# A change to a kernel

A Trainium2 kernel in Tile for eight cores. Each change is traced through the code before it is run; then its result is given, and at the end why.

## The inputs

From the reference program:

~~~python
D_MODEL = 1024
BATCH = 1
SEQ = 1024
DEPTH = 1
HEAD_DIM = D_MODEL // 16
CONV_HEADS = 6
POOL_GROUPS = 4
SGU_HEADS = 6
CONV_W = CONV_HEADS * HEAD_DIM
POOL_W = POOL_GROUPS * HEAD_DIM
SGU_W = SGU_HEADS * HEAD_DIM
D_MIX = CONV_W + POOL_W + SGU_W
D_IN = 3 * CONV_W + POOL_W + 2 * SGU_W
CONV_K = 3
POOL_WINDOWS = (2, 4, 8, 16)
CHUNK = 128
N_EXPERTS = 32
N_GROUPS = 4
EXPERTS_PER_GROUP = N_EXPERTS // N_GROUPS
TOP_K = 2
D_FF = D_MODEL // 2
ROW_BLOCK = 128
ADA_CHUNKS = 6
DEEPNORM_ALPHA = (2 * DEPTH) ** 0.25
DEEPNORM_BETA = (8 * DEPTH) ** -0.25
LN_EPS = 1e-5
kernel_name = "hybrid_conv_pool_sgu_grouped_moe_deepnorm"
_drawn_inputs = setup_float32
def setup_float32(seed: int = 0) -> dict:
    key = jax.random.key(0)
    ks = jax.random.split(key, 24)
    f32 = jnp.float32
    nrm = lambda k, shape, sc: jax.random.normal(k, shape, f32) * sc
    L, D = DEPTH, D_MODEL
    return {
        "x": nrm(ks[0], (BATCH, SEQ, D), 1.0),
        "c": nrm(ks[1], (BATCH, D), 1.0),
        "w_ada": nrm(ks[2], (L, D, ADA_CHUNKS * D), 0.5 * D ** -0.5),
        "b_ada": nrm(ks[3], (L, ADA_CHUNKS * D), 0.01),
        "w_in": nrm(ks[4], (L, D, D_IN), D ** -0.5),
        "conv_w": nrm(ks[5], (L, CONV_K, CONV_W), CONV_K ** -0.5),
        "conv_b": nrm(ks[6], (L, CONV_W), 0.01),
        "pool_w": nrm(ks[7], (L, POOL_GROUPS, HEAD_DIM, HEAD_DIM), HEAD_DIM ** -0.5),
        "pool_scale": 1.0 + nrm(ks[8], (L, POOL_W), 0.1),
        "sgu_ln_g": 1.0 + nrm(ks[9], (L, SGU_W), 0.01),
        "sgu_ln_b": nrm(ks[10], (L, SGU_W), 0.01),
        "sgu_w": nrm(ks[11], (L, SGU_HEADS, CHUNK, CHUNK), CHUNK ** -0.5),
        "sgu_b": 1.0 + nrm(ks[12], (L, SGU_HEADS, CHUNK), 0.01),
        "w_out": nrm(ks[13], (L, D_MIX, D), DEEPNORM_BETA * D_MIX ** -0.5),
        "ln1_g": 1.0 + nrm(ks[14], (L, D), 0.01),
        "ln1_b": nrm(ks[15], (L, D), 0.01),
        "w_router": nrm(ks[16], (D, N_EXPERTS), D ** -0.5),
        "b_router": nrm(ks[17], (N_EXPERTS,), 0.01),
        "w_gate": nrm(ks[18], (L, N_EXPERTS, D, D_FF), D ** -0.5),
        "w_up": nrm(ks[19], (L, N_EXPERTS, D, D_FF), D ** -0.5),
        "w_down": nrm(ks[20], (L, N_EXPERTS, D_FF, D), DEEPNORM_BETA * D_FF ** -0.5),
        "ln2_g": 1.0 + nrm(ks[21], (L, D), 0.01),
        "ln2_b": nrm(ks[22], (L, D), 0.01),
    }
def setup_float32(seed=0):
    import zlib
    import numpy as np
    out = dict(_drawn_inputs(seed))
    spreads = {}
    factors = {'b_ada': 3.76,
     'conv_b': 23.793,
     'pool_scale': 6.601,
     'sgu_ln_g': 23.529,
     'sgu_ln_b': 37.513,
     'sgu_b': 25.058,
     'ln1_g': 4.267,
     'ln1_b': 4.443,
     'b_router': 5.821,
     'ln2_g': 170.983,
     'ln2_b': 172.814}
    for name, (base, spread) in spreads.items():
        noise = np.random.default_rng([zlib.crc32(name.encode()), seed]).standard_normal(out[name].shape)
        drawn = base * np.exp(spread * noise) if base else spread * noise
        out[name] = __import__('jax').numpy.asarray(drawn.astype(out[name].dtype))
    for name, factor in factors.items():
        out[name] = (out[name] * factor).astype(out[name].dtype)
    return out
def setup_inputs():
    return {k: jnp.asarray(v).astype(jnp.bfloat16) for k, v in setup_float32(0).items()}
~~~

## The kernel

This version passes the check below. Parts that the changes do not touch are left out, as marked.

~~~python
import numpy as np
from concourse.libnrt import PhysicalAddress, get_dma_mask_from_physical, logical_to_physical_core_id
import concourse.bass as bass
from concourse import mybir
BF = mybir.dt.bfloat16
F16 = mybir.dt.float16
F32 = mybir.dt.float32
U32 = mybir.dt.uint32
I32 = mybir.dt.int32
ALU = mybir.AluOpType
ACTF = mybir.ActivationFunctionType
ALPHA = 2.0 ** 0.25
EPS = 1e-5
YS = 1.0 / 16
ALL = [list(range(8))]
# ... lines 16 to 24 left out
def kernel(tc, ins, outs):
    nc = tc.nc
    out = outs[0]
    V, S, G, PE, SP = nc.vector, nc.scalar, nc.gpsimd, nc.tensor, nc.sync
# ... lines 29 to 41 left out
    hd = nc.dram_tensor("hd", [1024, 1024], BF)
    yd = [nc.dram_tensor(f"yd{h}", [1152, 512], BF) for h in range(2)]
    pid = nc.partition_id()
    QB = 32
    SYNC = mybir.DependencyInfo(mybir.DependencyClass.Sync, mybir.DependencyReason.DATA)
    X = mybir.AxisListType.X
    with tc.sbuf_pool(name="wp", bufs=1) as wp, tc.sbuf_pool(name="cp", bufs=1) as cp:
        wall = wp.tile([128, 4, 12288], BF, name="wall")
# ... lines 50 to 52 left out
        idf = cp.tile([128, 128], F32, name="idf")
        idb = cp.tile([128, 128], BF, name="idb")
        tri = cp.tile([128, 128], BF, name="tri")
        trige = cp.tile([128, 128], BF, name="trige")
        onesb = cp.tile([128, 128], BF, name="onesb")
        onesf = cp.tile([128, 128], F32, name="onesf")
        iota1 = cp.tile([128, 128], BF, name="iota1")
# ... lines 60 to 64 left out
        pk = cp.tile([32, 128], BF, name="pk")
        pkaT = cp.tile([128, 16], F32, name="pkaT")
        pkT = cp.tile([128, 32], F32, name="pkT")
        xa = cp.tile([128, 1024], BF, name="xa")
        ada_all = cp.tile([128, 8, 6], F32, name="ada_all")
        adac = ada_all[:].rearrange("p a b -> p (a b)")
        A2 = cp.tile([128, 8], F32, name="A2")
        cols = cp.tile([128, 4, 8], BF, name="cols")
        B2 = cp.tile([128, 8], F32, name="B2")
        rbias = cp.tile([128, 32], F32, name="rbias")
        csb = cp.tile([128, 32], F32, name="csb")
        meta = cp.tile([128, 4], F32, name="meta")
        metaA = cp.tile([128, 8, 4], F32, name="metaA")
        lrow = [cp.tile([128, 1024], BF, name=f"lrow{i}") for i in range(4)]
        l1g, l1b, l2g, l2b = lrow
        g2bc = cp.tile([128, 1024], F32, name="g2bc")
        dmy = cp.tile([1, 8], F32, name="dmy")
        mp_cm = tc.sbuf_pool(name="mp", bufs=1)
        mp = mp_cm.__enter__()
        xhl = mp.tile([16, 1024], BF, name="xhl")
        wa = wall[:, 2, 0:6144].rearrange("p (k f) -> p k f", k=8)
# ... lines 86 to 88 left out
        wsn = mp.tile([128, 6, 128], BF, name="wsn")
        wsT = mp.tile([128, 6, 128], BF, name="wsT")
        pw = mp.tile([128, 2, 128], BF, name="pw")
# ... lines 92 to 94 left out
        wrf = mp.tile([128, 8, 32], BF, name="wrf")
        brr = mp.tile([1, 32], BF, name="brr")
        lnr = wall[0:1, 2, 6144:10240].rearrange("p (i f) -> p i f", i=4)
        wl = []
        def load(o, i, lag=3, after=None):
            d = SP.dma_start(out=o, in_=i)
            if after is not None:
                tc.add_manual_dep(d.ins, after.name, SYNC, reason="loads give way to an exchange")
            if len(wl) >= lag:
                tc.add_manual_dep(d.ins, wl[-lag].ins.name, SYNC, reason="load throttle")
            wl.append(d)
# ... lines 106 to 116 stand in the diff
            (tab[:], tab_d[bass.ds(pid, 1)].rearrange("o p f -> (o p) f")),
            (pk[0:8, :], ins["ln1_g"][0].rearrange("(r q) -> r q", q=128)),
            (pk[8:16, :], ins["ln1_b"][0].rearrange("(r q) -> r q", q=128)),
            (pk[16:25, :], ins["conv_w"][0].rearrange("k (r q) -> (k r) q", q=128)),
            (pk[25:28, :], ins["conv_b"][0].rearrange("(r q) -> r q", q=128)),
# ... lines 122 to 132 left out
        for c0, n in ((1792, 384), (1152, 256), (1408, 384), (384, 384), (768, 384), (0, 384)):
            for kh in range(2):
                ks = slice(4 * kh, 4 * kh + 4)
                dst = winA[:, ks, c0:c0 + n] if c0 < 1152 else winB[:, ks, c0 - 1152:c0 - 1152 + n]
# ... lines 137 to 142 left out
        for hf in range(2):
# ... lines 144 to 163 left out
        V.memset(mhalf[:], -0.5)
        dumpc = cp.tile([128, 1], F32, name="dumpc")
        i4 = cp.tile([128, 4], F32, name="i4")
        pcm = cp.tile([128, 1], F32, name="pcm")
        V.tensor_scalar(pcm[:], pcol[:], -128.0, None, ALU.add)
# ... lines 169 to 175 stand in the diff
            PE.transpose(pkps[:, 0:14], pka[0:14, :], idb[0:14, 0:14])
            V.tensor_copy(pkaT[:, 0:14], pkps[:, 0:14])
            csil = mp.tile([128, 8], F32, name="csil")
            c2 = mp.tile([128, 8, 2], BF, name="c2")
            S.activation(csil[:], pkaT[:, 0:8], ACTF.Silu)
            V.tensor_copy(c2[:, :, 0], csil[:])
# ... lines 182 to 190 stand in the diff
            V.tensor_add(ada_o[:], ada_t[:], adps[:, :, 1])
            with tc.collective(replica_groups=ALL, shared_outs=[ada_all[:]], sems=1, stream="a") as cc:
# ... lines 193 to 210 stand in the diff
                    return S.activation(t[:, k], xT[:, k, n0:144], ACTF.Identity, bias=adac[:, k:k + 1], scale=sc1[:, k:k + 1])
                return eng.tensor_scalar(t[:, k], xT[:, k, n0:144], sc1[:, k:k + 1], adac[:, k:k + 1], ALU.mult, ALU.add)
            for k, eng in enumerate((V, V, V, V, V, S, S, S)):
                hblk(eng, hT, k, 0)
            for k, eng in enumerate((V, V, V, S, S, S, G, G)):
                h_ins = hblk(eng, hf32, k, 16)
                if eng is S:
# ... lines 218 to 234 stand in the diff
                for k in range(8):
                    PE.matmul(dst, wcol(col, 128, k), hT[:, k, n0:n0 + n], start=(start and k == 0), stop=(stop and k == 7))
# ... lines 237 to 242 stand in the diff
            for k in range(8):
                PE.matmul(vps[:], hL[:, k], wcol(1792, 384, k), start=False, stop=(k == 7))
            pz = mp.tile([128, 2, 144], F32, name="pz")
            S.copy(pz[:], pps[:])
            vst = mp.tile([128, 6], F32, name="vst")
# ... lines 248 to 266 left out
            g1bc = mp.tile([128, 1024], F32, name="g1bc", tag="bigA")
            A2bc = mp.tile([128, 1024], F32, name="A2bc")
            B2bc = mp.tile([128, 1024], F32, name="B2bc")
            g1lo = mp.tile([128, 8], BF, name="g1lo")
            V.tensor_copy(cols[:, 0], adac[:, 16:24])
            V.tensor_sub(g1lo[:], adac[:, 16:24], cols[:, 0])
# ... lines 273 to 303 stand in the diff
            s8 = mp.tile([128, 144], F32, name="s8")
            s16 = mp.tile([128, 144], F32, name="s16")
            G.tensor_add(s2[:, :, 1:144], pz[:, :, 1:144], pz[:, :, 0:143])
            G.tensor_add(s4[:, :, 3:144], s2[:, :, 3:144], s2[:, :, 1:142])
            G.tensor_add(s8[:, 7:144], s4[:, 1, 7:144], s4[:, 1, 3:140])
# ... lines 309 to 311 left out
            G.tensor_scalar(plf[64:128, 0], s4[64:128, 0, 16:144], rcw[64:128, 0:1], None, ALU.mult)
            G.tensor_scalar(plf[0:64, 1], s8[0:64, 16:144], rcw[0:64, 1:2], None, ALU.mult)
            G.tensor_scalar(plf[64:128, 1], s16[64:128, 16:144], rcw[64:128, 1:2], None, ALU.mult)
            G.tensor_mul(plf[:, :, 0:16], plf[:, :, 0:16], cnt)
            plb = mp.tile([128, 2, 128], F16, name="plb")
# ... lines 317 to 338 stand in the diff
            cv = mp.tile([128, 3, 128], F32, name="cv", tag="vn")
            for b in range(3):
                w = lambda i: pkT[:, C_CW + 3 * i + b:C_CW + 3 * i + b + 1]
# ... lines 342 to 348 stand in the diff
                    PE.matmul(mps[:, b], onesb[0:1, :], sgb[:, h], start=True, stop=False)
                    PE.matmul(mps[:, b], vb[:, 128 * b:128 * b + 128], wsT[:, h], start=False, stop=False)
# ... lines 351 to 372 stand in the diff
                sl = slice(c0, c0 + n)
                for i, b in enumerate((5, 6, 7, 3, 4, 0, 1, 2)):
                    if b >= 5:
                        PE.matmul(ops_[:], yL[:, b - 5], wout[:, b, sl], start=(i == 0), stop=False)
                    PE.matmul(ops_[:], yT[:, b], wout[:, b, sl], start=False, stop=(i == 7))
                V.tensor_mul(r1[:, sl], ops_[:], g1bc[:, sl])
# ... lines 379 to 393 stand in the diff
            lgm = cp.tile([128, 32], F32, name="lgm")
            lg = cp.tile([128, 32], F32, name="lg")
            V.bn_aggr(ag1[:], st1[:].rearrange("p a b -> p (a b)"))
            G.tensor_scalar(rs1[:], ag1[:, 1:2], EPS, None, ALU.add)
# ... lines 398 to 448 stand in the diff
            gs = ep.tile([128, 8], F32, name="gs")
            V.memset(gs[:], -1.0)
            V.tensor_add(gs[:, 0:4], t8[:, :, 0], t8[:, :, 1])
            gm = ep.tile([128, 8], F32, name="gm")
            gi = ep.tile([128, 8], U32, name="gi")
# ... lines 454 to 469 left out
            V.reciprocal(sm[:], sm[:])
            V.tensor_scalar(meta[:, 2:4], tm[:, 0:2], sm[:], None, ALU.mult)
            with tc.collective(replica_groups=ALL, shared_outs=[metaA[:]], sems=1, stream="m") as cc:
                (recv,) = cc.sems
                inc = cc.remote_dma_broadcast_einops(metaA[:], meta[:], remote_sem=recv, repeat="R p f -> S p R f")
# ... lines 475 to 482 stand in the diff
            M = ep.tile([128, 8, 4], F32, name="M")
            Mb = ep.tile([128, 8, 4], BF, name="Mb")
            W = ep.tile([128, 8, 4], F32, name="W")
            bc4 = lambda i: metaA[:, :, i:i + 1].to_broadcast([128, 8, 4])
            V.tensor_tensor(a1[:], bc4(0), eb, ALU.is_equal)
            V.tensor_tensor(a2[:], bc4(1), eb, ALU.is_equal)
            V.tensor_add(Mb[:], a1[:], a2[:])
            V.tensor_copy(M[:], Mb[:])
            rkps = ps.tile([128, 8, 4], F32, name="rkps", tag="l")
# ... lines 492 to 520 stand in the diff
                    for m in range(2):
                        for f in range(2):
                            for k in range(8):
                                PE.matmul(gu[:, m, f], wslice(m * 4096 + k * 512 + (2 * fh + f) * 128, 128), XT[:, k], start=(k == 0), stop=(k == 7))
                                yield None
                    sg = ep.tile([128, 2, ns], F32, name="sg" + sfx, bufs=1 if sfx else 2)
# ... lines 527 to 536 stand in the diff
                    yps = ps.tile([ns, 512], F32, name="yps", tag="y", bufs=2)
                    for f in range(4):
                        PE.matmul(yps[:], aT[:, f], wslice(8192 + f * 1024 + 512 * hf, 512), start=(f == 0), stop=(f == 3))
                        yield
# ... lines 541 to 567 stand in the diff
                V.scalar_tensor_tensor(tok[:], isb[:, 1:2], ndump[0:ns], isb[:, 0:1], ALU.mult, ALU.add)
                last = V.tensor_scalar(six[:], tok[:], dumpc[0:ns], None, ALU.add)
                xg = ep.tile([ns, 1024], BF, name="xg" + sfx)
                G.indirect_dma_start(out=xg[:], out_offset=None, in_=hd[:, :],
# ... lines 572 to 605 stand in the diff
            nbe = ep.tile([128, 4], F32, name="nbe")
            cum = ep.tile([128, 5], F32, name="cum")
            V.tensor_scalar(thr[:], iota1[:, 0:nthr], float(QB), 128.0 - QB, ALU.mult, ALU.add)
            V.tensor_tensor(cmp_[:], tot[:].unsqueeze(2).to_broadcast([128, 4, nthr]), thr[:].unsqueeze(1).to_broadcast([128, 4, nthr]), ALU.is_gt)
            V.tensor_reduce(nbe[:], cmp_[:], X, ALU.add)
# ... lines 611 to 615 left out
            def overflow():
# ... lines 617 to 622 left out
                rkq = ep.tile([128, 8], F32, name="rkq")
                Wq = ep.tile([128, 8], F32, name="Wq")
# ... lines 625 to 636 left out
                V.tensor_scalar(rkq[:], rkq[:], offq[:], None, ALU.subtract)
                V.tensor_mul(sB[:], sA[:], i4[:])
                V.tensor_reduce(eq[:], sB[:], X, ALU.add)
                V.tensor_scalar(eqi[:], eq[:], 12288.0, None, ALU.mult)
# ... lines 641 to 684 stand in the diff
                (recv,) = cc.sems
                inc = cc.remote_dma_broadcast_einops(yall[:, hf], yd[hf][0:1024, :], remote_sem=recv, rearrange="R (S p) f -> S p R f")
                cc.wait_inc(recv, inc, acquire=[yall[:, hf]])
        with tc.psum_pool(name="pfin", bufs=1) as ps:
            st2 = ep.tile([128, 2, 6], F32, name="st2")
            sps = []
            for hf in range(2):
                sp_ = ps.tile([128, 512], F32, name="sps", bufs=2)
                sl = slice(512 * hf, 512 * hf + 512)
# ... lines 694 to 710 left out
            for hf in range(2):
                sl = slice(512 * hf, 512 * hf + 512)
# ... lines 713 to 715 left out
        def route(phys, logical, node):
            dst = logical_to_physical_core_id(logical - logical % 8, node, trn_type="TRN2")
            return PhysicalAddress.from_phys(dst), get_dma_mask_from_physical(phys, dst)
        with tc.collective(replica_groups=ALL, shared_outs=[oall[:, 0], oall[:, 1]], sems=2, stream="o") as cc:
            for arm in tc.SwitchCoreId([mybir.EngineType.Pool], n=256):
# ... lines 721 to 723 left out
                for hf in range(2):
                    cc.remote_dma(oall[:, hf, rank], ob[:, 512 * hf:512 * hf + 512], remote_sem=cc.sems[hf],
                                  pid=to.pnc, routing_id=to.rid, dma_engine_mask=mask)
                if rank == 0:
# ... lines 728 to 731 left out
                    for hf in range(2):
                        cc.wait_inc(cc.sems[hf], total, acquire=[oall[:, hf]])
        for hf in range(2):
            SP.dma_start(out=out[0].rearrange("(r p) f -> p r f", p=128)[:, :, 512 * hf:512 * hf + 512], in_=oall[:, hf])
        ep_cm.__exit__(None, None, None)
~~~

## The check

Each version is built for the chip and then run in the instruction-level simulator with its race detector on. The run must end, and the outputs must be finite and agree with the reference within bounds. A version can fail by a data race, a semaphore race, a deadlock, NaN or inf, wrong values, a read of memory that it has not written, or a refusal by the build. The simulator fills memory that was never written with NaN and refuses most reads of bytes that still belong to an earlier tile. Tile gives a tile its slot at its first write; tiles of one tag take their slots in the order in which the code first writes them, while other ready work may be reordered; a deadlock over slots is found when the kernel is built.

## Change 1, to the kernel above

~~~diff
--- before.py
+++ after.py
@@ -106,11 +106,12 @@
         SP.dma_start(out=pka[0:8, :], in_=ins["c"][0].rearrange("(r q) -> r q", q=128))
         SP.dma_start(out=pka[8:14, :], in_=ins["b_ada"][0].rearrange("(r q) -> r q", q=128))
         w_ada = ins["w_ada"][0].rearrange("(k p) f -> p k f", p=128)
+        xf = ins["x"][0]
         for a, b in ((0, 3), (3, 6), (6, 8)):
             load(wa[:, a:b], w_ada[:, a:b])
-        xf = ins["x"][0]
-        SP.dma_start(out=xa[:], in_=xf[bass.ds(pid * 128, 128), :])
-        SP.dma_start(out=xhl[:], in_=xf[bass.ds((pid * 128 + 1008) % 1024, 16), :])
+            if a == 0:
+                SP.dma_start(out=xa[:], in_=xf[bass.ds(pid * 128, 128), :])
+                SP.dma_start(out=xhl[:], in_=xf[bass.ds((pid * 128 + 1008) % 1024, 16), :])
         C_L1G, C_L1B, C_CW, C_CB, C_PS = 0, 8, 16, 25, 28
         V.memset(pw[:], 0.0)
         smalls = [
@@ -169,7 +170,7 @@
         V.tensor_scalar(dumpc[:], pcol[:], 1024.0, None, ALU.add)
         V.tensor_scalar(ndump[:], pcol[:], -1.0, -1024.0, ALU.mult, ALU.add)
         V.tensor_scalar(i4[:], iota1[:, 0:4], -1.0, None, ALU.add)
-        with tc.psum_pool(name="pmix", bufs=1) as ps:
+        with tc.manual_schedule(engines={mybir.EngineType.PE}), tc.psum_pool(name="pmix", bufs=1) as ps:
             def pt(shape, dt, nm):
                 return ps.tile(shape, dt, name=nm, tag="t", bufs=2)
             pkps = pt([128, 64], BF, "pkps")
@@ -182,9 +183,20 @@
             V.tensor_sub(c2[:, :, 1], csil[:], c2[:, :, 0])
             S.activation(dmy[:, 2:3], csil[0:1, 0:1], ACTF.Exp)
             adps = ps.tile([128, 6, 2], F32, name="adps", tag="a")
-            for k in range(8):
-                for j in range(6):
-                    PE.matmul(adps[:, j], wa[:, k, 128 * j:128 * j + 128], c2[:, k], start=(k == 0 and j == 0), stop=(k == 7 and j == 5))
+            def ada_mm(k0, k1):
+                for k in range(k0, k1):
+                    for j in range(6):
+                        PE.matmul(adps[:, j], wa[:, k, 128 * j:128 * j + 128], c2[:, k], start=(k == 0 and j == 0), stop=(k == 7 and j == 5))
+            ada_mm(0, 3)
+            xT = mp.tile([128, 8, 144], BF, name="xT", tag="dg")
+            for hf in range(2):
+                xps = pt([128, 4, 144], BF, "xps")
+                for k in range(4):
+                    kk = 4 * hf + k
+                    PE.transpose(xps[:, k, 0:16], xhl[:, 128 * kk:128 * kk + 128], idb[0:16, 0:16])
+                    PE.transpose(xps[:, k, 16:144], xa[:, 128 * kk:128 * kk + 128], idb[:])
+                V.tensor_copy(xT[:, 4 * hf:4 * hf + 4, :], xps[:])
+            ada_mm(3, 8)
             ada_o = mp.tile([128, 6], F32, name="ada_o")
             ada_t = mp.tile([128, 6], F32, name="ada_t")
             V.tensor_add(ada_t[:], adps[:, :, 0], pkaT[:, 8:14])
@@ -193,18 +205,10 @@
                 (recv,) = cc.sems
                 inc = cc.remote_dma_broadcast_einops(ada_all[:], ada_o[:], remote_sem=recv, repeat="R p f -> S p R f")
                 cc.wait_inc(recv, inc, acquire=[ada_all[:]])
-            xT = mp.tile([128, 8, 144], BF, name="xT", tag="dg")
-            for hf in range(2):
-                xps = pt([128, 4, 144], BF, "xps")
-                for k in range(4):
-                    kk = 4 * hf + k
-                    PE.transpose(xps[:, k, 0:16], xhl[:, 128 * kk:128 * kk + 128], idb[0:16, 0:16])
-                    PE.transpose(xps[:, k, 16:144], xa[:, 128 * kk:128 * kk + 128], idb[:])
-                V.tensor_copy(xT[:, 4 * hf:4 * hf + 4, :], xps[:])
             sc1 = mp.tile([128, 8], F32, name="sc1")
             hf32 = mp.tile([128, 8, 128], F32, name="hf32", tag="bigA")
             hT = mp.tile([128, 8, 144], F16, name="hT")
-            hL = mp.tile([128, 8, 128], BF, name="hL")
+            hL = mp.tile([128, 8, 128], BF, name="hL", tag="hL")
             V.tensor_scalar(sc1[:], adac[:, 8:16], 1.0, None, ALU.add)
             def hblk(eng, t, k, n0):
                 if eng is S:
@@ -218,17 +222,6 @@
                     h_act = h_ins
             V.tensor_sub(hL[:, 0:3], hf32[:, 0:3], hT[:, 0:3, 16:144])
             hl_last = V.tensor_sub(hL[:, 3:8], hf32[:, 3:8], hT[:, 3:8, 16:144])
-            pkps2 = pt([128, 64], BF, "pkps2")
-            PE.transpose(pkps2[:, 0:30], pk[0:30, :], idb[0:30, 0:30])
-            with tc.issue_after(hl_last.ins):
-                V.tensor_copy(pkT[:, 0:16], pkps2[:, 0:16])
-                V.tensor_scalar(pkT[:, 16:30], pkps2[:, 16:30], YS, None, ALU.mult)
-            wps = pt([128, 6, 128], BF, "wps")
-            for j in range(6):
-                PE.transpose(wps[:, j], wsn[:, j], idb[:])
-            with tc.issue_after(h_act.ins):
-                S.copy(wsT[:].rearrange("s h t -> s (h t)").rearrange("s (p j) -> s j p", j=6), wps[:])
-                V.tensor_mul(wsT[:], wsT[:], trige[:].unsqueeze(1).to_broadcast([128, 6, 128]))
             def wcol(col, n, k):
                 return winA[:, k, col:col + n] if col < 1152 else winB[:, k, col - 1152:col - 1152 + n]
             def zhi(dst, col, n0, n, start=True, stop=True):
@@ -237,6 +230,11 @@
             vps = ps.tile([128, 384], F32, name="vps", tag="z", bufs=3)
             for k in range(8):
                 PE.matmul(vps[:], hT[:, k, 16:144], wcol(1792, 384, k), start=(k == 0), stop=False)
+            pkps2 = pt([128, 64], BF, "pkps2")
+            PE.transpose(pkps2[:, 0:30], pk[0:30, :], idb[0:30, 0:30])
+            with tc.issue_after(hl_last.ins):
+                V.tensor_copy(pkT[:, 0:16], pkps2[:, 0:16])
+                V.tensor_scalar(pkT[:, 16:30], pkps2[:, 16:30], YS, None, ALU.mult)
             pps = ps.tile([128, 2, 144], F32, name="pps", tag="z", bufs=3)
             for b in range(2):
                 zhi(pps[:, b], 1152 + 128 * b, 0, 144)
@@ -273,31 +271,14 @@
             V.tensor_copy(cols[:, 1], A2[:])
             V.tensor_copy(cols[:, 2], B2[:])
             V.tensor_copy(cols[:, 3], adac[:, 40:48])
-            for i, dst in enumerate((g1bc, A2bc, B2bc)):
-                for hf in range(2):
-                    rps = pt([128, 4, 128], F32, "rps")
-                    for k in range(4):
-                        c = 4 * hf + k
-                        PE.matmul(rps[:, k], cols[:, i, c:c + 1].to_broadcast([128, 128]), idb[:], start=True, stop=(i > 0))
-                        if i == 0:
-                            PE.matmul(rps[:, k], g1lo[:, c:c + 1].to_broadcast([128, 128]), idb[:], start=False, stop=True)
-                    S.activation(dst[:, 512 * hf:512 * hf + 512], rps[:].rearrange("p a b -> p (a b)"), ACTF.Copy, scale=1.0 if i else 1.0 / YS)
-            wrp = mp.tile([128, 8, 32], F32, name="wrp", tag="tt")
-            wr32 = mp.tile([128, 8, 32], F32, name="wr32")
-            V.tensor_copy(wr32[:], wrf[:])
-            V.tensor_mul(wrp[:], wr32[:], A2[:].unsqueeze(2).to_broadcast([128, 8, 32]))
-            rsum = mp.tile([128, 2, 32], F32, name="rsum")
-            V.tensor_reduce(rsum[:, 1], wrp[:].rearrange("p k e -> p e k"), X, ALU.add)
-            G.tensor_mul(wr32[:], wr32[:], B2[:].unsqueeze(2).to_broadcast([128, 8, 32]))
-            V.tensor_reduce(rsum[:, 0], wr32[:].rearrange("p k e -> p e k"), X, ALU.add)
-            rbp = ps.tile([128, 2, 32], F32, name="rbp", tag="a")
-            PE.matmul(rbp[:].rearrange("p a b -> p (a b)"), onesf[:], rsum[:].rearrange("p a b -> p (a b)"), start=True, stop=False)
-            PE.matmul(rbp[:, 0], onesb[0:1, :], brr[:], start=False, stop=True)
-            V.tensor_copy(rbias[:], rbp[:, 0])
-            V.tensor_copy(csb[:], rbp[:, 1])
-            wrh = cp.tile([128, 2, 8, 32], BF, name="wrh")
-            V.tensor_copy(wrh[:, 0], wrp[:])
-            V.tensor_sub(wrh[:, 1], wrp[:], wrh[:, 0])
+            def row_form(i, dst, hf):
+                rps = pt([128, 4, 128], F32, "rps")
+                for k in range(4):
+                    c = 4 * hf + k
+                    PE.matmul(rps[:, k], cols[:, i, c:c + 1].to_broadcast([128, 128]), idb[:], start=True, stop=(i > 0))
+                    if i == 0:
+                        PE.matmul(rps[:, k], g1lo[:, c:c + 1].to_broadcast([128, 128]), idb[:], start=False, stop=True)
+                S.activation(dst[:, 512 * hf:512 * hf + 512], rps[:].rearrange("p a b -> p (a b)"), ACTF.Copy, scale=1.0 if i else 1.0 / YS)
             G.tensor_scalar(pz[:, :, 0:16], pz[:, :, 0:16], tab[:, 0:1], None, ALU.mult)
             s2 = mp.tile([128, 2, 144], F32, name="s2")
             s4 = mp.tile([128, 2, 144], F32, name="s4")
@@ -317,22 +298,36 @@
             G.tensor_sub(plb[:], plf[:], pz[:, :, 16:144])
             yT = mp.tile([128, 8, 128], F16, name="yT")
             yL = mp.tile([128, 3, 128], BF, name="yL")
+            wrp = mp.tile([128, 8, 32], F32, name="wrp", tag="tt")
+            wr32 = mp.tile([128, 8, 32], F32, name="wr32")
+            V.tensor_copy(wr32[:], wrf[:])
+            V.tensor_mul(wrp[:], wr32[:], A2[:].unsqueeze(2).to_broadcast([128, 8, 32]))
             ups = ps.tile([128, 3, 128], F32, name="ups", tag="z", bufs=3)
             for b in range(3):
+                row_form(*((0, g1bc, 0), (0, g1bc, 1), (1, A2bc, 0))[b])
                 zhi(ups[:, b], 1408 + 128 * b, 16, 128, stop=False)
                 for k in range(8):
                     PE.matmul(ups[:, b], wcol(1408 + 128 * b, 128, k), hL[:, k], start=False, stop=(k == 7))
             us = mp.tile([128, 3, 128], F32, name="us")
             ys = mp.tile([128, 3, 128], F32, name="ys")
             S.activation(us[:], ups[:], ACTF.Copy, scale=YS)
+            wps = pt([128, 6, 128], BF, "wps")
+            for j in range(6):
+                PE.transpose(wps[:, j], wsn[:, j], idb[:])
+            with tc.issue_after(h_act.ins):
+                S.copy(wsT[:].rearrange("s h t -> s (h t)").rearrange("s (p j) -> s j p", j=6), wps[:])
+                V.tensor_mul(wsT[:], wsT[:], trige[:].unsqueeze(1).to_broadcast([128, 6, 128]))
             gcps = ps.tile([128, 3, 144], F32, name="gcps", tag="z", bufs=3)
             for b in range(3):
                 zhi(gcps[:, b], 384 + 128 * b, 0, 144)
+            row_form(1, A2bc, 1)
             gcs = mp.tile([128, 3, 144], F32, name="gcs", tag="gcs")
             S.copy(gcs[:], gcps[:])
+            row_form(2, B2bc, 0)
             xcps = ps.tile([128, 3, 144], F32, name="xcps", tag="z", bufs=3)
             for b in range(3):
                 zhi(xcps[:, b], 768 + 128 * b, 0, 144)
+            row_form(2, B2bc, 1)
             tt = mp.tile([128, 3, 144], F32, name="tt", tag="tt")
             V.tensor_mul(tt[:], gcs[:], xcps[:])
             V.tensor_scalar(tt[:, :, 0:16], tt[:, :, 0:16], tab[:, 0:1], None, ALU.mult)
@@ -342,7 +337,15 @@
                 V.tensor_scalar(cv[:, b], tt[:, b, 16:144], w(2), pkT[:, C_CB + b:C_CB + b + 1], ALU.mult, ALU.add)
                 V.scalar_tensor_tensor(cv[:, b], tt[:, b, 15:143], w(1), cv[:, b], ALU.mult, ALU.add)
                 V.scalar_tensor_tensor(cv[:, b], tt[:, b, 14:142], w(0), cv[:, b], ALU.mult, ALU.add)
-            for hh in range(2):
+            rsum = mp.tile([128, 2, 32], F32, name="rsum")
+            V.tensor_reduce(rsum[:, 1], wrp[:].rearrange("p k e -> p e k"), X, ALU.add)
+            V.tensor_mul(wr32[:], wr32[:], B2[:].unsqueeze(2).to_broadcast([128, 8, 32]))
+            V.tensor_reduce(rsum[:, 0], wr32[:].rearrange("p k e -> p e k"), X, ALU.add)
+            wrh = cp.tile([128, 2, 8, 32], BF, name="wrh")
+            V.tensor_copy(wrh[:, 0], wrp[:])
+            V.tensor_sub(wrh[:, 1], wrp[:], wrh[:, 0])
+            gbps = ps.tile([128, 3, 128], F32, name="gbps", tag="z", bufs=3)
+            def sgu(hh):
                 mps = ps.tile([128, 3, 128], F32, name="mps", tag="m")
                 for b in range(3):
                     h = 2 * b + hh
@@ -351,22 +354,29 @@
                     PE.matmul(mps[:, b], vbl[:, 128 * b:128 * b + 128], wsT[:, h], start=False, stop=True)
                 sl = slice(64 * hh, 64 * hh + 64)
                 V.tensor_mul(ys[sl], us[sl], mps[sl])
-            S.copy(yT[:, 5:8], ys[:])
-            V.tensor_sub(yL[:], ys[:], yT[:, 5:8])
-            plps = ps.tile([128, 2, 128], F32, name="plps", tag="m")
-            for b in range(2):
-                PE.matmul(plps[:, b], pw[:, b], plb[:, b], start=True, stop=True)
-            for b in range(2):
-                S.activation(yT[:, 3 + b], plps[:, b], ACTF.Copy, scale=pkT[:, C_PS + b:C_PS + b + 1])
-            gbps = ps.tile([128, 3, 128], F32, name="gbps", tag="z", bufs=3)
             for b in range(3):
+                if b < 2:
+                    sgu(b)
+                else:
+                    S.copy(yT[:, 5:8], ys[:])
+                    V.tensor_sub(yL[:], ys[:], yT[:, 5:8])
+                    plps = ps.tile([128, 2, 128], F32, name="plps", tag="m")
+                    for b in range(2):
+                        PE.matmul(plps[:, b], pw[:, b], plb[:, b], start=True, stop=True)
+                    for b in range(2):
+                        S.activation(yT[:, 3 + b], plps[:, b], ACTF.Copy, scale=pkT[:, C_PS + b:C_PS + b + 1])
+                rbp = ps.tile([128, 2, 32], F32, name="rbp", tag="a")
+                PE.matmul(rbp[:].rearrange("p a b -> p (a b)"), onesf[:], rsum[:].rearrange("p a b -> p (a b)"), start=True, stop=False)
+                PE.matmul(rbp[:, 0], onesb[0:1, :], brr[:], start=False, stop=True)
+                V.tensor_copy(rbias[:], rbp[:, 0])
+                V.tensor_copy(csb[:], rbp[:, 1])
                 zhi(gbps[:, b], 128 * b, 16, 128)
             V.tensor_mul(yT[:, 0:3, :], cv[:], gbps[:])
             xh = cp.tile([128, 1024], F32, name="xh")
             r1 = mp.tile([128, 1024], F32, name="r1")
             h2b = cp.tile([128, 1024], BF, name="h2b")
             st1 = mp.tile([128, 4, 6], F32, name="st1")
-            xhT = wall[:, 3, 9216:11264].rearrange("p (h k t) -> p h k t", h=2, k=8)
+            rT = mp.tile([128, 8, 128], F16, name="rT", tag="hL")
             lps = ps.tile([128, 32], F32, name="lps", tag="l")
             for c0, n in ((0, 512), (512, 256), (768, 256)):
                 ops_ = ps.tile([128, n], F32, name="ops_", tag="z", bufs=3)
@@ -379,15 +389,15 @@
                 V.scalar_tensor_tensor(r1[:, sl], xa[:, sl], ALPHA, r1[:, sl], ALU.mult, ALU.add)
                 for q in range(c0, c0 + n, 256):
                     V.bn_stats(st1[:, q // 256], r1[:, q:q + 256])
-                ks = slice(c0 // 128, (c0 + n) // 128)
-                tps = pt([128, n // 128, 128], F32, "tps2")
-                for k in range(c0 // 128, (c0 + n) // 128):
-                    PE.transpose(tps[:, k - c0 // 128], r1[:, 128 * k:128 * k + 128], idf[:])
-                S.copy(xhT[:, 0, ks], tps[:])
-                V.tensor_sub(xhT[:, 1, ks], tps[:], xhT[:, 0, ks])
+            for k0, nk in ((0, 4), (4, 2), (6, 2)):
+                ks = slice(k0, k0 + nk)
+                tps = pt([128, nk, 128], F32, "tps2")
+                for k in range(k0, k0 + nk):
+                    PE.transpose(tps[:, k - k0], r1[:, 128 * k:128 * k + 128], idf[:])
+                S.copy(rT[:, ks], tps[:])
             for k in range(8):
-                for i, (a, b) in enumerate(((0, 0), (0, 1), (1, 0))):
-                    PE.matmul(lps[:], xhT[:, a, k], wrh[:, b, k], start=(k == 0 and i == 0), stop=(k == 7 and i == 2))
+                for i in range(2):
+                    PE.matmul(lps[:], rT[:, k], wrh[:, i, k], start=(k == 0 and i == 0), stop=(k == 7 and i == 1))
             ag1 = mp.tile([128, 2], F32, name="ag1")
             rs1 = mp.tile([128, 1], F32, name="rs1")
             nm1 = mp.tile([128, 1], F32, name="nm1")
@@ -398,51 +408,44 @@
             G.tensor_tensor(rs1[:], rs1[:], mhalf[:], ALU.pow)
             V.tensor_scalar(lgm[:], csb[:], ag1[:, 0:1], None, ALU.mult)
             V.tensor_sub(lgm[:], lps[:], lgm[:])
-            for hf in range(2):
+            G.tensor_scalar(nm1[:], ag1[:, 0:1], rs1[:], -1.0, ALU.mult, ALU.mult)
+            V.scalar_tensor_tensor(A2bc[:, 0:512], r1[:, 0:512], ag1[:, 0:1], A2bc[:, 0:512], ALU.subtract, ALU.mult)
+            V.scalar_tensor_tensor(lg[:], lgm[:], rs1[:], rbias[:], ALU.mult, ALU.add)
+            mx = cp.tile([128, 1], F32, name="mx")
+            V.tensor_reduce(mx[:], lg[:], X, ALU.max, negate=True)
+            V.scalar_tensor_tensor(h2b[:, 0:512], A2bc[:, 0:512], rs1[:], B2bc[:, 0:512], ALU.mult, ALU.add)
+            for hf in (1, 0):
                 sl = slice(512 * hf, 512 * hf + 512)
-                V.scalar_tensor_tensor(A2bc[:, sl], r1[:, sl], ag1[:, 0:1], A2bc[:, sl], ALU.subtract, ALU.mult)
-            lgi = V.scalar_tensor_tensor(lg[:], lgm[:], rs1[:], rbias[:], ALU.mult, ALU.add)
-            G.tensor_scalar(nm1[:], ag1[:, 0:1], rs1[:], -1.0, ALU.mult, ALU.mult)
-            for hf in range(2):
-                sl = slice(512 * hf, 512 * hf + 512)
-                V.scalar_tensor_tensor(h2b[:, sl], A2bc[:, sl], rs1[:], B2bc[:, sl], ALU.mult, ALU.add)
                 S.activation(xh[:, sl], r1[:, sl], ACTF.Identity, bias=nm1[:], scale=rs1[:])
-        def load_expert(e, after=None, early=None, n_early=0):
-            n = [0]
-            def gate():
-                n[0] += 1
-                return early if n[0] <= n_early else after
+            G.tensor_mul(A2bc[:, 512:1024], A2bc[:, 512:1024], xh[:, 512:1024])
+            G.tensor_add(h2b[:, 512:1024], A2bc[:, 512:1024], B2bc[:, 512:1024])
+        def load_expert(e, after=None, lag=3):
             for m, nm in enumerate(("w_gate", "w_up")):
                 wv = wall[:, e, 4096 * m:4096 * m + 4096].rearrange("p (k f) -> p k f", k=8)
                 sv = ins[nm][0, e].rearrange("(k p) f -> p k f", p=128)
                 for kh in range(2):
-                    load(wv[:, 4 * kh:4 * kh + 4], sv[:, 4 * kh:4 * kh + 4], after=gate())
+                    load(wv[:, 4 * kh:4 * kh + 4], sv[:, 4 * kh:4 * kh + 4], lag, after)
             wv = wall[:, e, 8192:12288].rearrange("p (k f) -> p k f", k=4)
             sv = ins["w_down"][0, e].rearrange("(k p) f -> p k f", p=128)
             for kh in range(2):
-                load(wv[:, 2 * kh:2 * kh + 2], sv[:, 2 * kh:2 * kh + 2], after=gate())
-        load_expert(0)
+                load(wv[:, 2 * kh:2 * kh + 2], sv[:, 2 * kh:2 * kh + 2], lag, after)
+        load_expert(0, lag=2)
         czero = cp.tile([128, 512], BF, name="czero")
         V.memset(czero[:], 0.0)
+        def zero_rows(h, after=None):
+            for r in range(0, 9, 3):
+                load(yd[h][128 * r:128 * r + 384, :].rearrange("(a p) f -> p a f", p=128),
+                     czero[:].unsqueeze(1).to_broadcast([128, 3, 512]), 2, after)
+        zero_rows(0)
         mp_cm.__exit__(None, None, None)
         ep_cm = tc.sbuf_pool(name="ep", bufs=1)
         ep = ep_cm.__enter__()
-        def send_rows(h):
-            rows = hd[:, :].rearrange("(r h p) f -> h r p f", r=8, h=2)[h]
-            with tc.collective(replica_groups=ALL, shared_outs=[rows], sems=1, stream=f"h{h}") as cc:
-                (recv,) = cc.sems
-                inc = cc.remote_dma_broadcast_einops(rows, h2b[64 * h:64 * h + 64], remote_sem=recv, repeat="R p f -> S R p f")
-                cc.wait_inc(recv, inc, acquire=[rows])
-            return cc.last_trigger.ins
-        send_rows(0)
         x1h = ep.tile([128, 1024], BF, name="x1h")
         x1l = ep.tile([128, 1024], BF, name="x1l")
         x1f = ep.tile([128, 1024], F32, name="x1f", tag="r2")
-        with tc.psum_pool(name="prt", bufs=1) as ps:
-            mx = ep.tile([128, 1], F32, name="mx")
+        with tc.manual_schedule(engines={mybir.EngineType.PE}), tc.psum_pool(name="prt", bufs=1) as ps:
             ee = ep.tile([128, 4, 8], F32, name="ee")
-            V.tensor_reduce(mx[:], lg[:], X, ALU.max, negate=True)
-            S.activation(ee[:].rearrange("p a b -> p (a b)"), lg[:], ACTF.Exp, bias=mx[:])
+            exp_i = S.activation(ee[:].rearrange("p a b -> p (a b)"), lg[:], ACTF.Exp, bias=mx[:])
             t8 = ep.tile([128, 4, 8], F32, name="t8")
             for g in range(4):
                 V.max(t8[:, g], ee[:, g])
@@ -475,8 +478,23 @@
                 cc.wait_inc(recv, inc, acquire=[metaA[:]])
             meta_sent = cc.last_trigger.ins
             with tc.issue_after(meta_sent):
-                rows_sent = send_rows(1)
+                with tc.collective(replica_groups=ALL, shared_outs=[hd[:, :]], sems=1, stream="h") as cc:
+                    (recv,) = cc.sems
+                    inc = cc.remote_dma_broadcast_einops(hd[:, :], h2b[:], remote_sem=recv, repeat="R p f -> S (R p) f")
+                    cc.wait_inc(recv, inc, acquire=[hd[:, :]])
             S.activation(dmy[:, 3:4], tm[0:1, 0:1], ACTF.Silu)
+            with tc.issue_after(exp_i.ins):
+                for hf in range(2):
+                    rps = ps.tile([128, 4, 128], F32, name="rps2", tag="t", bufs=2)
+                    for k in range(4):
+                        c = 4 * hf + k
+                        PE.matmul(rps[:, k], cols[:, 3, c:c + 1].to_broadcast([128, 128]), idb[:], start=True, stop=True)
+                    S.copy(g2bc[:, 512 * hf:512 * hf + 512], rps[:].rearrange("p a b -> p (a b)"))
+                for i in range(4):
+                    for hf in range(2):
+                        lps_ = ps.tile([128, 512], F32, name="lps_", tag="t", bufs=2)
+                        PE.matmul(lps_[:], onesb[0:1, :], lnr[:, i, 512 * hf:512 * hf + 512], start=True, stop=True)
+                        S.copy(lrow[i][:, 512 * hf:512 * hf + 512], lps_[:])
             eb = tab[:, 1:5].unsqueeze(1).to_broadcast([128, 8, 4])
             a1 = ep.tile([128, 8, 4], F32, name="a1")
             a2 = ep.tile([128, 8, 4], F32, name="a2")
@@ -492,29 +510,25 @@
             PE.matmul(rkps[:].rearrange("p a b -> p (a b)"), tri[:], Mb[:].rearrange("p a b -> p (a b)"), start=True, stop=False)
             for k in range(7):
                 PE.matmul(rkps[:, k + 1:8], onesb[:], Mb[:, k:k + 1].to_broadcast([128, 7 - k, 4]), start=False, stop=(k == 6))
-            totps = ps.tile([128, 4], F32, name="totps", tag="l2")
-            for k in range(8):
-                PE.matmul(totps[:], onesb[:], Mb[:, k], start=(k == 0), stop=(k == 7))
             V.tensor_mul(a1[:], a1[:], bc4(2))
             V.tensor_mul(a2[:], a2[:], bc4(3))
             V.tensor_add(W[:], a1[:], a2[:])
             rk = ep.tile([128, 8, 4], F32, name="rk")
             V.scalar_tensor_tensor(rk[:], rkps[:], 1.0, M[:], ALU.add, ALU.mult)
-            tot = ep.tile([128, 4], F32, name="tot")
-            S.copy(tot[:], totps[:])
-        with tc.psum_pool(name="pex", bufs=1) as ps:
+        with tc.manual_schedule(engines={mybir.EngineType.PE}), tc.psum_pool(name="pex", bufs=1) as ps:
             def mkR(nm):
                 t = ep.tile([128, 8, 4], F16, name=nm)
                 V.memset(t[:], 1.0)
                 V.scalar_tensor_tensor(t[:, :, 0], iota1[:, 0:8], 128.0, pcm[:].to_broadcast([128, 8]), ALU.mult, ALU.add)
                 return t
-            def gateup_gen(ns, xg, wslice, sfx=""):
+            def xpose(ns, xg, sfx=""):
                 xps = ps.tile([128, 8, ns], BF, name="xps2", tag="t", bufs=2)
                 for k in range(8):
                     PE.transpose(xps[:, k], xg[:, 128 * k:128 * k + 128], idb[0:ns, 0:ns])
                 XT = ep.tile([128, 8, ns], BF, name="XT" + sfx, bufs=1 if sfx else 2)
                 S.copy(XT[:, 0:4], xps[:, 0:4])
-                yield V.tensor_copy(XT[:, 4:8], xps[:, 4:8])
+                return XT, V.tensor_copy(XT[:, 4:8], xps[:, 4:8])
+            def gateup_gen(ns, XT, wslice, sfx=""):
                 aT = ep.tile([128, 4, ns], BF, name="aT" + sfx, bufs=1 if sfx else 2)
                 for fh in range(2):
                     gu = ps.tile([128, 2, 2, ns], F32, name="gu", tag="g", bufs=3)
@@ -527,10 +541,10 @@
                     S.activation(sg[:], gu[:, 0], ACTF.Silu)
                     V.tensor_mul(aT[:, 2 * fh:2 * fh + 2], sg[:], gu[:, 1])
                 yield aT
-            def gateup(*a):
-                for r in gateup_gen(*a):
-                    pass
-                return r
+            def run(gen, n=1000):
+                for _, r in zip(range(n), gen):
+                    if r is not None:
+                        return r
             def down_gen(ns, aT, wt, six, wslice):
                 for hf in range(2):
                     ysb = ep.tile([ns, 512], BF, name="ysb", bufs=6)
@@ -541,27 +555,22 @@
                     V.scalar_tensor_tensor(ysb[:], yps[:], wt[:], g2bc[0:ns, 512 * hf:512 * hf + 512], ALU.mult, ALU.mult)
                     G.indirect_dma_start(out=yd[hf][:, :], out_offset=bass.IndirectOffsetOnAxis(ap=six[:, 0:1], axis=0),
                                          in_=ysb[:], in_offset=None, compute_op=ALU.add)
-            def down(*a):
-                for _ in down_gen(*a):
-                    pass
-            def dispatch(ns, rke, We, R, sfx, warm=0):
+            def onehot(ns, rke, We, R, sfx, ng=0):
                 P = ep.tile([128, 8, ns], F16, name="P" + sfx)
+                for b in range(8):
+                    (G if b >= 8 - ng else V).tensor_scalar(P[:, b], iota1[:, 0:ns], rke[:, b:b + 1], None, ALU.is_equal)
+                V.tensor_copy(R[:, :, 2], We)
+                V.tensor_sub(R[:, :, 3], We, R[:, :, 2])
+                return P
+            def dispatch(ns, P, R, sfx):
                 ips = ps.tile([ns, 4], F32, name="ips", tag="i")
                 isb = ep.tile([ns, 4], F32, name="isb" + sfx)
                 tok = ep.tile([ns, 1], F32, name="tok" + sfx)
                 gix = ep.tile([ns, 1], U32, name="gix" + sfx)
                 six = ep.tile([ns, 1], U32, name="six" + sfx)
                 wt = ep.tile([ns, 1], F32, name="wt" + sfx)
-                V.tensor_copy(R[:, :, 2], We)
-                V.tensor_sub(R[:, :, 3], We, R[:, :, 2])
-                for b in range(8):
-                    (G if warm and b >= 6 else V).tensor_scalar(P[:, b], iota1[:, 0:ns], rke[:, b:b + 1], None, ALU.is_equal)
                 for b in range(8):
                     PE.matmul(ips[:], P[:, b], R[:, b], start=(b == 0), stop=(b == 7))
-                if warm:
-                    wm2 = ps.tile([128, 512], F32, name="wm2", tag="y", bufs=2)
-                    for _ in range(warm):
-                        PE.matmul(wm2[:], idb[:], P[:, 0:4].rearrange("p a b -> p (a b)"), start=True, stop=True)
                 gixi = V.tensor_copy(gix[:], ips[:, 0:1])
                 V.tensor_copy(isb[:], ips[:])
                 V.tensor_add(wt[:], isb[:, 2:3], isb[:, 3:4])
@@ -572,34 +581,22 @@
                                      in_offset=bass.IndirectOffsetOnAxis(ap=gix[:, 0:1], axis=0))
                 return xg, wt, six, last, gixi
             Rs = [mkR(f"R{i}") for i in range(5)]
-            blk = [dispatch(128, rk[:, :, e], W[:, :, e], Rs[e], f"s{e}", (1, 1)[e]) for e in range(2)]
-            with tc.issue_after(blk[0][4].ins):
-                for hf in range(2):
-                    rps = ps.tile([128, 4, 128], F32, name="rps2", tag="y", bufs=2)
-                    for k in range(4):
-                        c = 4 * hf + k
-                        PE.matmul(rps[:, k], cols[:, 3, c:c + 1].to_broadcast([128, 128]), idb[:], start=True, stop=True)
-                    S.copy(g2bc[:, 512 * hf:512 * hf + 512], rps[:].rearrange("p a b -> p (a b)"))
-            for i in range(4):
-                with tc.issue_after(blk[1][4].ins):
-                    for hf in range(2):
-                        lps_ = ps.tile([128, 512], F32, name="lps_", tag="y", bufs=2)
-                        PE.matmul(lps_[:], onesb[0:1, :], lnr[:, i, 512 * hf:512 * hf + 512], start=True, stop=True)
-                        S.copy(lrow[i][:, 512 * hf:512 * hf + 512], lps_[:])
-            load_expert(1, blk[0][4].ins, rows_sent, 2)
-            for hf in range(2):
-                for r in range(0, 9, 3):
-                    load(yd[hf][128 * r:128 * r + 384, :].rearrange("(a p) f -> p a f", p=128),
-                         czero[:].unsqueeze(1).to_broadcast([128, 3, 512]), after=blk[0][4].ins)
+            oh = lambda e: onehot(128, rk[:, :, e], W[:, :, e], Rs[e], f"s{e}", int(e == 0))
+            blk = [dispatch(128, oh(e), Rs[e], f"s{e}") for e in range(2)]
+            load_expert(1, blk[1][4].ins)
+            zero_rows(1, blk[1][4].ins)
             load_expert(2, blk[1][4].ins)
             load_expert(3, blk[1][4].ins)
             wst = lambda e: (lambda off, n: wflat[:, e * 12288 + off:e * 12288 + off + n])
             wdy = lambda er: (lambda off, n: wflat[:, bass.ds(er + off, n)])
-            g0 = gateup_gen(128, blk[0][0], wst(0))
-            with tc.issue_after(next(g0).ins):
-                blk += [dispatch(128, rk[:, :, e], W[:, :, e], Rs[e], f"s{e}") for e in (2, 3)]
-            for prev in g0:
-                pass
+            totps = ps.tile([128, 4], F32, name="totps", tag="i")
+            for k in range(8):
+                PE.matmul(totps[:], onesb[:], Mb[:, k], start=(k == 0), stop=(k == 7))
+            tot = ep.tile([128, 4], F32, name="tot")
+            S.copy(tot[:], totps[:])
+            wm2 = ps.tile([128, 512], F32, name="wm2", tag="y", bufs=2)
+            for _ in range(7):
+                PE.matmul(wm2[:], idb[:], h2b[:, 0:512], start=True, stop=True)
             nthr = (1024 - 128) // QB
             thr = ep.tile([128, nthr], F32, name="thr")
             cmp_ = ep.tile([128, 4, nthr], F32, name="cmp")
@@ -641,44 +638,55 @@
                 V.tensor_scalar(qv[:], qv[:], 1.0, None, ALU.add)
                 er = PE.value_load(eqi[0:1, 0:1], min_val=0, max_val=3 * 12288)
                 return rkq, Wq, er
+            wf = [wst(0), wst(1), wst(2), wst(3)]
+            XT, xt_copy = xpose(128, blk[0][0])
+            with tc.issue_after(xt_copy.ins):
+                Ps = [oh(2), oh(3)]
+            g = gateup_gen(128, XT, wf[0])
+            run(g, 32)
+            XT = xpose(128, blk[1][0])[0]
+            aT0 = run(g)
+            blk.append(dispatch(128, Ps[0], Rs[2], "s2"))
+            g = gateup_gen(128, XT, wf[1])
+            run(g, 32)
+            blk.append(dispatch(128, Ps[1], Rs[3], "s3"))
+            aT1 = run(g)
+            XT = xpose(128, blk[2][0])[0]
+            run(down_gen(128, aT0, blk[0][1], blk[0][2], wf[0]))
             rkq, Wq, er0 = overflow()
-            blk.append(dispatch(QB, rkq, Wq, Rs[4], "q"))
+            Pq = onehot(QB, rkq, Wq, Rs[4], "q")
             nov = ep.tile([128, 1], I32, name="nov")
             V.tensor_scalar(nov[:], cum[:, 4:5], -1.0, 0.0, ALU.add, ALU.max)
-            wf = [wst(0), wst(1), wst(2), wst(3), wdy(er0)]
-            nsl = [128, 128, 128, 128, QB]
+            wf.append(wdy(er0))
+            g = gateup_gen(128, XT, wf[2])
+            run(g, 32)
+            blk.append(dispatch(QB, Pq, Rs[4], "q"))
+            XT = xpose(128, blk[3][0])[0]
+            aT2 = run(g)
             with tc.issue_after(blk[4][3].ins):
                 V.scalar_tensor_tensor(x1f[:], xh[:], ALPHA, l1g[:], ALU.mult, ALU.mult)
                 V.scalar_tensor_tensor(x1f[:], l1b[:], ALPHA, x1f[:], ALU.mult, ALU.add)
                 V.tensor_copy(x1h[:], x1f[:])
                 V.tensor_sub(x1l[:], x1f[:], x1h[:])
-            for i in (1, 2):
-                aT = gateup(128, blk[i][0], wf[i])
-                down(128, prev, blk[i - 1][1], blk[i - 1][2], wf[i - 1])
-                prev = aT
-            g3 = gateup_gen(128, blk[3][0], wf[3])
-            gq = gateup_gen(QB, blk[4][0], wf[4], "q")
-            aTq = None
-            next(g3)
-            next(gq)
+            run(down_gen(128, aT1, blk[1][1], blk[1][2], wf[1]))
+            g3 = gateup_gen(128, XT, wf[3])
+            gq = gateup_gen(QB, xpose(QB, blk[4][0], "q")[0], wf[4], "q")
             for i in range(64):
                 next(g3)
                 if i % 2:
                     next(gq)
             aT3 = next(g3)
-            for _ in down_gen(128, prev, blk[2][1], blk[2][2], wf[2]):
-                for _ in range(3):
-                    next(gq)
-            while aTq is None:
-                aTq = next(gq)
-            down(128, aT3, blk[3][1], blk[3][2], wf[3])
-            down(QB, aTq, blk[4][1], blk[4][2], wf[4])
+            for _ in down_gen(128, aT2, blk[2][1], blk[2][2], wf[2]):
+                run(gq, 3)
+            aTq = run(gq)
+            run(down_gen(128, aT3, blk[3][1], blk[3][2], wf[3]))
+            run(down_gen(QB, aTq, blk[4][1], blk[4][2], wf[4]))
             nloop = nc.values_load(nov[0:1, 0:1], min_val=0, max_val=2048 // QB)
             with tc.For_i(0, nloop, 1):
                 rkl, Wl, erl = overflow()
-                xgl, wtl, sixl, _, _ = dispatch(QB, rkl, Wl, Rs[4], "q")
-                aTl = gateup(QB, xgl, wdy(erl), "q")
-                down(QB, aTl, wtl, sixl, wdy(erl))
+                xgl, wtl, sixl, _, _ = dispatch(QB, onehot(QB, rkl, Wl, Rs[4], "q"), Rs[4], "q")
+                aTl = run(gateup_gen(QB, xpose(QB, xgl, "q")[0], wdy(erl), "q"))
+                run(down_gen(QB, aTl, wtl, sixl, wdy(erl)))
         yall = ep.tile([128, 2, 8, 512], BF, name="yall")
         for hf in range(2):
             with tc.collective(replica_groups=ALL, shared_outs=[yall[:, hf]], sems=1, stream=f"y{hf}") as cc:
~~~

### Trace

1. The hunks in order.
 - Loads: `xa` and `xhl` are issued after the first `wa` piece.
 - `pmix` now sits under `manual_schedule` for the PE, so PE instructions keep code order.
 - The `adps` matmuls are split 0–3 and 3–8, with the `xT` transposes (tag "t") between them. `hL` gets tag "hL".
 - `pkps2` and `wps` (tag "t") move later. `row_form` is spread over the `ups`, `gcps` and `xcps` blocks.
 - `wrp` (tag "tt") and `wr32` move, and `rsum` and `wrh` now follow `cv`. The router bias `rbp` (tag "a") moves into a loop with `sgu`, `plps` (tag "m") and `gbps` (tag "z").
 - `xhT` is replaced by `rT` (F16, tag "hL"). The logits take 16 matmuls.
 - `h2b` is split between V and G. `load_expert` takes a lag, and the zero rows of `yd` move.
 - One "h" collective replaces two. `g2bc` and `lrow` are formed in `prt`.
 - In `pex`, `totps` takes tag "i", `xpose`, `onehot` and `run` appear, and blocks are interleaved.

2. Loads. In `for a, b in ((0, 3), (3, 6), (6, 8))`, `a == 0` holds once, so each of `xa` and `xhl` is written once. `xf` is now set before the loop. Both buffers are whole before the transposes read them.

3. `ada_mm`. Trip (0,3) covers k = 0, 1, 2 and has start only at k = 0, j = 0; trip (3,8) ends with stop at k = 7, j = 5. Between them, PE writes only `xps`, a tile of tag "t". Could its transposes clear the bits of `adps`? The Trainium skill's PSUM page says that a first matmul clears the bits of its own 2 KiB bank only. Tags "a" and "t" have different slots, padded to one bank each, so the sum of `adps` survives.

4. PSUM total in `pmix`: t 2, z 3, a 1, m 1, l 1, which is 8 banks of 8. `rps` is 4·128·4 = 2048 bytes, one bank, and `wps` is 1536 bytes.

5. Tag "tt", one slot. `wrp` is first written before `tt`, but `V.tensor_reduce(rsum[:, 1], wrp...)` and the two `wrh` lines that read `wrp` now stand after `V.tensor_mul(tt[:], gcs[:], xcps[:])` in the code. Does `tt` wait for readers that wait for `tt`? Those readers need `wrp`, `rsum` and `wrh`; none reads `tt` or `cv`. V is not in the manual set, so ready work may pass the blocked `tt` write. `wrp` is then released and `tt` gets the slot. No cycle is shown.

6. Tag "hL". drop Both are 8·128·2 = 2048 bytes per partition. `rT` F16 against `wrh` BF has the same operand kinds as `hT` against the `winA` columns, both 2-byte. No slot problem follows.

7. Tag "z", three slots. Printed order: `vps`, `pps`, `ups`, `gcps`, `xcps`, `gbps`, then the `ops_` tiles. `gcps` and `xcps` reuse the slots released by `vps` and `pps`, and `gbps` that of `ups`, once `S.activation(us[:], ups[:], ...)` has read it. None of these readers needs a later PE instruction, so the manual PE order does not stall here on the printed lines.

8. The new loop `for b in range(3):` before `yT[:, 0:3]`. `gbps` is `[128, 3, 128]`.
 - Trip b = 0: `sgu(0)` runs; its inner `b` is local to the function, so the outer name keeps 0. `rbp` is formed. `zhi(gbps[:, b], 128 * b, 16, 128)` writes `gbps[:, 0]` from columns 0–127.
 - Trip b = 1: `sgu(1)` runs, `rbp` again, and `gbps[:, 1]` is written from columns 128–255.
 - Trip b = 2: the `else` branch runs. It contains `for b in range(2): PE.matmul(plps[:, b], ...)` and `for b in range(2): S.activation(yT[:, 3 + b], ...)`. These are plain statements in the same scope, so they rebind `b`.

9. What does `b` hold at the `zhi` line of the last trip? Both inner loops end with b = 1, and the `rbp` lines do not set it. The call is then `zhi(gbps[:, 1], 128, 16, 128)`: it rewrites the second third from columns 128–255. Columns 256–383 of the weight are never used, and no line writes `gbps[:, 2]`.

10. Who else could fill `gbps[:, 2]`? Each `zhi` matmul into `gbps` outputs 128 columns of its own `dst`. A start clears the written-bits over the bank but stores nothing beyond its output, as the Trainium skill states for PSUM. The tile spans bytes 0–1535 of its slot; bytes 1024–1535 receive no write under the name `gbps`. `V.tensor_mul(yT[:, 0:3, :], cv[:], gbps[:])` then reads all 1536 bytes. On the order of step 7 the slot was last used by `ups`, which filled the same 1536 bytes, so those bytes still belong to the earlier tile. Had an unseen z tile shifted the rotation, the bytes would still not be `gbps`'s own.

11. `rbp` three times over: one slot of tag "a", each tile read by two V copies before the next. The results are equal and `rsum` is complete first, so this is waste, not a fault.

12. `h2b` upper half: G multiplies `A2bc[:, 512:1024]` by `xh`, which S wrote first as (r1 − mean)·rs1, then adds `B2bc`. All are SBUF operands, legal for G. `nm1` precedes its use by S.

13. `prt`: `lnr` lies in `wall[0:1, 2]`, read before `load_expert(2)` overwrites it; the tile dependency on `wall` orders them. `cols[:, 3]` was written in `pmix`.

14. `pex`: tag "i" passes from the `ips` tiles to `totps` and on to later `ips`, each read promptly by V or S. `run(g, 32)` stops after 32 of the 64 bare yields, and the next `run(g)` resumes and returns `aT`. `wm2` reads the complete `h2b[:, 0:512]` and its output is unread. `overflow()` uses `cum` after it is formed. No failure is shown here.

15. Weighing. The slot order of "tt" and the changed logit precision in `rT` are only possibilities, and the first closes. The rebinding of `b` happens on every schedule: the last third of `gbps` is unwritten when V multiplies it, well before any output exists. The forecast is a refused read of bytes that `gbps` never wrote.

Verdict before the run: it reads memory that it has not written, or goes out of bounds (chance of passing: 4 in 100).

### Result

The version read memory that it had not written, or went out of bounds.

~~~text
concourse.bass_interp.WorkerFailure: Worker process crashed during simulation: 1 (exit code 1), 2 (exit code 1), 3 (exit code 1), 4 (exit code 1), 5 (exit code 1), 6 (exit code 1), 7 (exit code 1), 8 (exit code 1)
Worker 1 raised RuntimeError: Attempt to read data for psum tensor gbps_605 (id: 18) accessed memory that's potentially conflicting with
- ups_428 (line 305, id: 8)
(The other workers' errors are in this exception's `raised`, and on stderr.)
~~~

## Trying a fix

Steps 8 to 10 found this fault: the inner `for b in range(2):` loops leave b = 1, so the last `zhi` call rewrites `gbps[:, 1]`. The message's `gbps_605` is that tile, read by the multiply with `cv`; `ups_428` is the slot's earlier tile, which still owns the unwritten third.

~~~diff
--- before.py
+++ after.py
@@ -362,13 +362,13 @@
                     V.tensor_sub(yL[:], ys[:], yT[:, 5:8])
                     plps = ps.tile([128, 2, 128], F32, name="plps", tag="m")
-                    for b in range(2):
-                        PE.matmul(plps[:, b], pw[:, b], plb[:, b], start=True, stop=True)
-                    for b in range(2):
-                        S.activation(yT[:, 3 + b], plps[:, b], ACTF.Copy, scale=pkT[:, C_PS + b:C_PS + b + 1])
-                rbp = ps.tile([128, 2, 32], F32, name="rbp", tag="a")
-                PE.matmul(rbp[:].rearrange("p a b -> p (a b)"), onesf[:], rsum[:].rearrange("p a b -> p (a b)"), start=True, stop=False)
-                PE.matmul(rbp[:, 0], onesb[0:1, :], brr[:], start=False, stop=True)
-                V.tensor_copy(rbias[:], rbp[:, 0])
-                V.tensor_copy(csb[:], rbp[:, 1])
+                    for pb in range(2):
+                        PE.matmul(plps[:, pb], pw[:, pb], plb[:, pb], start=True, stop=True)
+                    for pb in range(2):
+                        S.activation(yT[:, 3 + pb], plps[:, pb], ACTF.Copy, scale=pkT[:, C_PS + pb:C_PS + pb + 1])
+                    rbp = ps.tile([128, 2, 32], F32, name="rbp", tag="a")
+                    PE.matmul(rbp[:].rearrange("p a b -> p (a b)"), onesf[:], rsum[:].rearrange("p a b -> p (a b)"), start=True, stop=False)
+                    PE.matmul(rbp[:, 0], onesb[0:1, :], brr[:], start=False, stop=True)
+                    V.tensor_copy(rbias[:], rbp[:, 0])
+                    V.tensor_copy(csb[:], rbp[:, 1])
                 zhi(gbps[:, b], 128 * b, 16, 128)
             V.tensor_mul(yT[:, 0:3, :], cv[:], gbps[:])
~~~

With `pb` in the inner loops, `b` stays 2 and the third `zhi` call writes `gbps[:, 2]` from columns 256 to 383, so the multiply reads only its own bytes. Forming `rbp` once, in the last trip, removes two equal repeats and adds no tile. The remaining risks lie behind the first fault: the router logits from the F16 `rT` and the rearranged expert blocks. None showed a fault in the trace. Chance of passing: 80 in 100.

The patched version passed the check.

The run confirms that `gbps[:, 2]` is now written from its own columns; the patched version was not run on a chip. The patch cures the fault. Renaming the inner index to `pb` would be expected to do so alone; moving `rbp` into the last trip was not needed for it, was not tested alone, and gives up the change's `rbp` matmuls in the first two trips. The message names tiles, so the multiply as reader is inferred from the printed lines.

## Why change 1 failed

The rule is the stated check: most reads of bytes that still belong to an earlier tile are refused, this multiply's among them. Before the change the two `plps` loops ended ahead of `for b in range(3):`, whose header set `b` anew for each `zhi` call.

The fault would reach a chip's output too (not run): the Trainium skill's PSUM page says a first matmul clears bits, not data, so the multiply would take old `ups` values for a third of the convolution gate.

The trace in hindsight. The forecast was right; steps 8 to 10 decided it. The result settles the doubt in step 10 about an unseen shift of the rotation: the earlier tile is `ups`.

Step 11 holds: the printed `rbp` tile has no `bufs` and the pool has `bufs=1`, so tag "a" has one slot. The patched version forms `rbp` once, which removes the waste that the step names. Recounted, step 4's eight banks, step 6's 2048 bytes and step 14's 64 yields hold.

Step 5 is borne out, since a deadlock over slots is found when the kernel is built and the failing version reached the simulator. Steps 12 to 14 concern lines after the refused read; the patched version keeps those lines and passed, and with them the F16 `rT` that step 15 left open. Step 7 rested on printed order, with the lines between partly left out.

To carry over. When a change folds straight-line blocks into a Python loop, check whether an inner loop rebinds the outer index before a later line of the same trip uses it, and count which slices of the tile are then written.
